# A change to a kernel

A Trainium2 kernel in Tile. Each change is traced through the code before it is run; then its result is given, and at the end why.

## The inputs

From the reference program:

~~~python
D_MODEL = 1024
BATCH = 1
SEQ = 1024
DEPTH = 1
D_FF = 2816
CONV_K = 4
CHUNK = 64
EPS = 1e-6
GDN_HEADS = 8
GDN_HEAD_DIM = 128
GDN_W = GDN_HEADS * GDN_HEAD_DIM
SSM_HEADS = 16
SSM_HEAD_DIM = 64
SSM_GROUPS = 2
SSM_STATE = 128
SSM_W = SSM_HEADS * SSM_HEAD_DIM
SSM_BC_W = 2 * SSM_GROUPS * SSM_STATE
MIX_W = GDN_W + SSM_W
IN_W = 4 * GDN_W + 2 * GDN_HEADS + 2 * SSM_W + SSM_BC_W + SSM_HEADS
DT_MIN = 0.001
DT_MAX = 0.1
A_MIN = 1.0
A_MAX = 16.0
kernel_name = "hybrid_gdn_mamba2_macaron"
_drawn_inputs = setup_inputs
def setup_inputs(seed: int = 0) -> dict:
    key = jax.random.key(seed)
    ks = jax.random.split(key, 23)
    f32 = jnp.float32
    def dense(k, shape, fan_in):
        return jax.random.normal(k, shape, f32) * (fan_in ** -0.5)
    def gain(k, shape):
        return 1.0 + 0.02 * jax.random.normal(k, shape, f32)
    def dt_bias(k, n):
        dt = jnp.exp(jax.random.uniform(k, (DEPTH, n), f32, math.log(DT_MIN), math.log(DT_MAX)))
        return dt + jnp.log(-jnp.expm1(-dt))
    def a_log(k, n):
        return jnp.log(jax.random.uniform(k, (DEPTH, n), f32, A_MIN, A_MAX))
    return {
        "x": jax.random.normal(ks[0], (BATCH, SEQ, D_MODEL), f32),
        "ffn1_norm": gain(ks[1], (DEPTH, D_MODEL)),
        "ffn1_w_gate": dense(ks[2], (DEPTH, D_MODEL, D_FF), D_MODEL),
        "ffn1_w_up": dense(ks[3], (DEPTH, D_MODEL, D_FF), D_MODEL),
        "ffn1_w_down": dense(ks[4], (DEPTH, D_FF, D_MODEL), D_FF),
        "mix_norm": gain(ks[5], (DEPTH, D_MODEL)),
        "w_in": dense(ks[6], (DEPTH, D_MODEL, IN_W), D_MODEL),
        "gdn_conv_w": dense(ks[7], (DEPTH, CONV_K, 3 * GDN_W), CONV_K),
        "gdn_a_log": a_log(ks[8], GDN_HEADS),
        "gdn_dt_bias": dt_bias(ks[9], GDN_HEADS),
        "gdn_norm_w": gain(ks[10], (DEPTH, GDN_HEAD_DIM)),
        "ssm_conv_w": dense(ks[11], (DEPTH, CONV_K, SSM_W + SSM_BC_W), CONV_K),
        "ssm_conv_b": 0.02 * jax.random.normal(ks[12], (DEPTH, SSM_W + SSM_BC_W), f32),
        "ssm_a_log": a_log(ks[13], SSM_HEADS),
        "ssm_dt_bias": dt_bias(ks[14], SSM_HEADS),
        "ssm_d": 1.0 + 0.1 * jax.random.normal(ks[15], (DEPTH, SSM_HEADS), f32),
        "ssm_norm_w": gain(ks[16], (DEPTH, SSM_W)),
        "w_out": dense(ks[17], (DEPTH, MIX_W, D_MODEL), MIX_W),
        "ffn2_norm": gain(ks[18], (DEPTH, D_MODEL)),
        "ffn2_w_gate": dense(ks[19], (DEPTH, D_MODEL, D_FF), D_MODEL),
        "ffn2_w_up": dense(ks[20], (DEPTH, D_MODEL, D_FF), D_MODEL),
        "ffn2_w_down": dense(ks[21], (DEPTH, D_FF, D_MODEL), D_FF),
        "final_norm": gain(ks[22], (D_MODEL,)),
    }
def setup_inputs(seed=0):
    import zlib
    import numpy as np
    out = dict(_drawn_inputs(seed))
    spreads = {}
    factors = {'ffn1_norm': 5.068,
     'mix_norm': 2.769,
     'gdn_norm_w': 53.665,
     'ssm_conv_b': 19.326,
     'ssm_norm_w': 119.6,
     'ffn2_norm': 28.744,
     'final_norm': 22.579,
     'ssm_d': 39.44}
    for name, (base, spread) in spreads.items():
        noise = np.random.default_rng([zlib.crc32(name.encode()), seed]).standard_normal(out[name].shape)
        drawn = base * np.exp(spread * noise) if base else spread * noise
        out[name] = jnp.asarray(drawn.astype(out[name].dtype))
    for name, factor in factors.items():
        out[name] = (out[name] * factor).astype(out[name].dtype)
    return out
~~~

## The kernel

This version passes the check below. Parts that the changes do not touch are left out, as marked.

~~~python
from contextlib import ExitStack, nullcontext
import numpy as np
import concourse.bacc as bacc
import concourse.bass as bass
import concourse.tile as tile
from concourse import bass_utils, mybir
from concourse._compat import with_exitstack
from concourse.masks import make_identity
F32 = mybir.dt.float32
F32R = mybir.dt.float32r
I32 = mybir.dt.int32
BF16 = mybir.dt.bfloat16
AF = mybir.ActivationFunctionType
ALU = mybir.AluOpType
AX = mybir.AxisListType
PSUM = bass.MemoryType.PSUM
DRAM = bass.MemoryType.DRAM
P = 128
L = 1024
D = 1024
NB = L // P
NK = D // P
D_FF = 2816
NF2 = D_FF // 256
EPS = 1e-6
GH = 8
SH = 16
NG = GH + SH
DOWN_STEPS = [(i, min(2, NF2 - i)) for i in range(0, NF2, 2)]
COL_Q, COL_K, COL_V, COL_GZ = 0, 1024, 2048, 3072
COL_BA = 4096
COL_SZ = 4112
COL_XS = 5136
COL_B = 6160
COL_C = 6416
COL_DT = 6672
NEG = -1.0e30
@with_exitstack
def kernel_body(
    ctx: ExitStack, tc: tile.TileContext,
    x, ffn1_norm, ffn1_w_gate, ffn1_w_up, ffn1_w_down, mix_norm, w_in,
    gdn_conv_w, gdn_a_log, gdn_dt_bias, gdn_norm_w,
    ssm_conv_w, ssm_conv_b, ssm_a_log, ssm_dt_bias, ssm_d, ssm_norm_w, w_out,
    ffn2_norm, ffn2_w_gate, ffn2_w_up, ffn2_w_down, final_norm, out,
):
    nc = tc.nc
    V, A, G, T = nc.vector, nc.scalar, nc.gpsimd, nc.tensor
    ps = ctx.enter_context(tc.tile_pool(name="ps", bufs=1, space=PSUM))
    dram = ctx.enter_context(tc.tile_pool(name="dram", bufs=1, space=DRAM))
    const = ctx.enter_context(tc.tile_pool(name="const", bufs=1))
    wp = ctx.enter_context(tc.tile_pool(name="wp", bufs=2))
    ha = ctx.enter_context(tc.tile_pool(name="ha", bufs=1, reuse_waits="tile"))
    PS_BUFS = {"pj": 3, "mx": 2, "sc": 2, "oo": 1}
    def psum(tag):
        return ps.tile([P, 512], F32, name="ps_" + tag, tag=tag, bufs=PS_BUFS[tag])
    x_v = x[0].rearrange("(b p) d -> p b d", p=P)
    out_v = out[0].rearrange("(b p) d -> p b d", p=P)
    x_scr = dram.tile([P, NB, D], F32, name="x_scr")
    z_scr = [dram.tile([P, L], F32, name=f"z_scr{i}") for i in range(GH)]
# ... lines 60 to 66 stand in the diff
    ident = const.tile([P, P], F32, name="ident")
    make_identity(nc, ident)
    triu = const.tile([P, P], F32, name="triu")
    G.memset(triu, 1.0)
    G.affine_select(out=triu, in_=triu, compare_op=ALU.is_ge, fill=0.0, base=0,
                    pattern=[[1, P]], channel_multiplier=-1)
    ones = const.tile([P, P], F32, name="ones")
    G.memset(ones, 1.0)
    cols = const.tile([P, 96 + 48 + 12 + 9 + 24], F32, name="cols")
    cw_g = cols[:, 0:96].rearrange("p (t c) -> p t c", t=4)
    cw_s = cols[:, 96:144].rearrange("p (t c) -> p t c", t=4)
    cb_s = cols[:, 144:156]
    nw = cols[:, 156:165]
    nrm = [cols[:, 165 + 8 * i:173 + 8 * i] for i in range(3)]
    def load_cols(pool):
        st = pool.tile([96, P], F32, name="colst", tag="q")
        st2 = pool.tile([93, P], F32, name="colst2", tag="q")
        G.dma_start(out=st, in_=gdn_conv_w[0].rearrange("t (c p) -> (t c) p", p=P))
        G.dma_start(out=st2[0:48], in_=ssm_conv_w[0].rearrange("t (c p) -> (t c) p", p=P))
        G.dma_start(out=st2[48:60], in_=ssm_conv_b[0].rearrange("(c p) -> c p", p=P))
        G.dma_start(out=st2[60:61], in_=gdn_norm_w)
        G.dma_start(out=st2[61:69], in_=ssm_norm_w[0].rearrange("(c p) -> c p", p=P))
        for i, w in enumerate((ffn1_norm, mix_norm, ffn2_norm)):
            G.dma_start(out=st2[69 + 8 * i:77 + 8 * i], in_=w[0].rearrange("(c p) -> c p", p=P))
        pc = psum("mx")
        T.transpose(pc[:, 0:96], st, ident[0:96, 0:96])
        last = T.transpose(pc[:, 96:189], st2, ident[0:93, 0:93])
        return last, V.tensor_copy(cols, pc[:, 0:189])
    def rsqrt_into(pool, y, v, tag):
        n = v.shape[1]
        V.tensor_scalar(out=y.bitcast(I32), in0=v.bitcast(I32), scalar1=-0.5,
                        scalar2=1597463007.0, op0=ALU.mult, op1=ALU.add)
        t = pool.tile([P, n], F32, name="rs_t", tag=tag)
        for _ in range(3):
            V.scalar_tensor_tensor(out=t, in0=y, scalar=-0.5, in1=v, op0=ALU.mult, op1=ALU.mult)
            V.tensor_tensor(out=t, in0=t, in1=y, op=ALU.mult)
            V.scalar_tensor_tensor(out=y, in0=t, scalar=1.5, in1=y, op0=ALU.add, op1=ALU.mult)
    def mm3(o, wh, wl, mh, ml, first, last):
        T.matmul(o, lhsT=wh, rhs=mh, start=first, stop=False)
        T.matmul(o, lhsT=wh, rhs=ml, start=False, stop=False)
        return T.matmul(o, lhsT=wl, rhs=mh, start=False, stop=last)
    def wsplit(pool, st, tag):
        sh = list(st.shape)
        hi = pool.tile(sh, F32R, name="whi" + tag, tag="whi" + tag)
        lo = pool.tile(sh, F32R, name="wlo" + tag, tag="wlo" + tag)
        for j in range(2):
            if sh[1] < NK:
                n = sh[1] // 2
                sl = (slice(None), slice(j * n, (j + 1) * n))
            else:
                sl = (slice(None), slice(None), slice(j * P, (j + 1) * P))
            A.copy(out=hi[sl], in_=st[sl])
            V.tensor_tensor(out=lo[sl], in0=st[sl], in1=hi[sl].bitcast(F32), op=ALU.subtract)
        return hi, lo
    def load_cols_w(w, c0, c1=None):
        st = wp.tile([P, NK, 256], F32, name="wst", tag="wst")
        wv = w.rearrange("(k p) c -> p k c", p=P)
        if c1 is None:
            nc.sync.dma_start(out=st, in_=wv[:, :, c0:c0 + 256])
        else:
            nc.sync.dma_start(out=st[:, :, 0:P], in_=wv[:, :, c0:c0 + P])
            nc.sync.dma_start(out=st[:, :, P:2 * P], in_=wv[:, :, c1:c1 + P])
        return wsplit(wp, st, "")
    def load_rows_w(pool, w, r0, tag):
        st = wp.tile([P, 2, D], F32, name="wst", tag="wst")
        nc.sync.dma_start(out=st, in_=w[r0:r0 + 256].rearrange("(c p) d -> p c d", p=P))
        return wsplit(pool, st, tag)
    def blocks(pool, name):
        t = [pool.tile([P, D], F32, name=name, tag=f"x{b}") for b in range(NB)]
        return t
    def rms_stats(pool, xt, b0, nb, junk):
        ss = pool.tile([P, nb], F32, name="ss")
        for i in range(nb):
            A.activation(out=junk, in_=xt[b0 + i], func=AF.Square, accum_out=ss[:, i:i + 1])
        v = pool.tile([P, nb], F32, name="ssv")
        V.tensor_scalar(out=v, in0=ss, scalar1=1.0 / D, scalar2=EPS, op0=ALU.mult, op1=ALU.add)
        r = pool.tile([P, nb], F32, name="rstd")
        rsqrt_into(pool, r, v, "rst")
        return r
    def normalise(half, pool, xt, tags=None, jtag=None):
# ... lines 147 to 164 left out
    def normalise_pairs(pool, xt, jtag):
        junk = ha.tile([P, 2, D], BF16, name="junk2", tag=jtag)
        sums = [pool.tile([P, 2], F32, name="ss") for _ in range(2)]
# ... lines 168 to 245 left out
    A_GROUPS = ((3, 2, 1, 5), (4, 7, 6))
# ... lines 247 to 278 left out
        prod(H, bank, st, m, True)
        if t is not None:
            A.copy(out=t, in_=bank)
            st[f"m{m}"] = t
    def first_products(pool, H, ops):
        for st in ops:
            open_bank(H, st, "c21", 2, pool.tile([P, 512], F32, name="m2f"))
            prod(H, st["c21"], st, 4, False)
        for st in ops:
            open_bank(H, st, "c12", 3, pool.tile([P, 512], F32, name="m3", tag="q"))
    def gate_up_all(pool, H, w_gate, w_up, scr, raws, ops, last, work, tail, side):
        todo = [(p, w) for p in range(NF2) for w in (w_gate, w_up)]
        loads = todo[4:]
        def wtile(gate, name):
            return work.tile([P, 512], F32, name=name, tag="sg" if gate else "mu", bufs=8 if gate else 3)
        def next_load():
            raws.pop(0)
            if loads:
                pn, wn = loads.pop(0)
                raws.append(a_load(wn, pn))
        for c, m in (("c22", 6), ("c11", 7)):
            for j, st in enumerate(ops):
                open_bank(H, st, c, m, wtile(True, f"m{m}"), ("pj", "oo")[j])
            if m == 6:
                for st in ops:
                    prod(H, st["c12"], st, 5, False)
        s12, s21 = (wtile(True, name) for name in ("sg12", "sg21"))
        nxt = [{}]
        def gated(o, bank, j):
            if j == 0:
                return A.activation(out=o, in_=bank, func=AF.Silu)
            return V.tensor_tensor(out=o, in0=bank, in1=o, op=ALU.mult)
        with tc.issue_after(last[0].ins), tc.issue_after(last[1].ins):
            for j, st in enumerate(ops):
                q, pp = st["m3"], st["m2"]
                V.tensor_tensor(out=q, in0=q, in1=pp, op=ALU.subtract)
                V.tensor_tensor(out=pp, in0=st["c21"], in1=q, op=ALU.add)
                V.tensor_tensor(out=pp, in0=pp, in1=st["c12"], op=ALU.subtract)
                if j == 0:
                    gated(s12, st["c12"], 0)
                    silu = gated(s21, st["c21"], 0)
                    grp = a_ops(pool, *((raws[0], m, nxt[0]) for m in A_GROUPS[0]))
        with tc.issue_after(silu.ins), tc.issue_after(grp[0].ins), tc.issue_after(grp[1].ins):
            grp = a_ops(pool, *((raws[0], m, nxt[0]) for m in A_GROUPS[1]))
        next_load()
        with tc.issue_after(grp[1].ins):
            gated(s12, ops[1]["c12"], 1)
            gated(s21, ops[1]["c21"], 1)
            for st in ops:
                V.tensor_tensor(out=st["m2"], in0=st["m7"], in1=st["m2"], op=ALU.add)
                V.tensor_tensor(out=st["m6"], in0=st["m6"], in1=st["m3"], op=ALU.add)
        for st in ops:
            open_bank(H, st, "c1", 1, None, "sc")
        def first_hid(after):
            with tc.issue_after(after[1].ins):
                for j, st in enumerate(ops):
                    pp, r = st["m2"], st["m6"]
                    V.tensor_tensor(out=pp, in0=st["c1"], in1=pp, op=ALU.add)
                    V.tensor_tensor(out=r, in0=st["c1"], in1=r, op=ALU.add)
                    if j == 0:
                        A.activation(out=pp, in_=pp, func=AF.Silu)
                        A.activation(out=r, in_=r, func=AF.Silu)
                        s11, s22 = pp, r
                V.tensor_tensor(out=s11, in0=pp, in1=s11, op=ALU.mult)
                V.tensor_tensor(out=s22, in0=r, in1=s22, op=ALU.mult)
                hid_store(work, scr, 0, s12, s22, s11, s21)
        sg = None
        for i, (p, w) in enumerate(todo):
            if i < 2:
                continue
            gate = w is w_gate
            st = nxt.pop(0)
            if i + 1 < len(todo):
                nxt.append({})
            def prep(grp):
                if nxt:
                    made = a_ops(pool, *((raws[0], m, nxt[0]) for m in A_GROUPS[grp]))
                    if i == 2 and grp == 0:
                        first_hid(made)
                    with ExitStack() as pins:
# ... lines 359 to 365 stand in the diff
                if raws and grp == 1:
                    next_load()
            def wt(name):
                return wtile(gate, name)
            open_bank(H, st, "c12", 3, pool.tile([P, 512], F32, name="m3", tag="q"))
            open_bank(H, st, "c21", 2, wt("m2"))
            open_bank(H, st, "c11", 1, wt("m1"))
            q, pp, r = st["m3"], st["m2"], st["m1"]
            V.tensor_tensor(out=q, in0=q, in1=pp, op=ALU.subtract)
            V.tensor_tensor(out=r, in0=r, in1=q, op=ALU.add)
            prod(H, st["c12"], st, 5, False)
            prep(0)
            prod(H, st["c21"], st, 4, False)
            V.tensor_tensor(out=pp, in0=st["c21"], in1=q, op=ALU.add)
            V.tensor_tensor(out=pp, in0=pp, in1=st["c12"], op=ALU.subtract)
            if gate:
                s12, s21 = wt("sg12"), wt("sg21")
                A.activation(out=s12, in_=st["c12"], func=AF.Silu)
                A.activation(out=s21, in_=st["c21"], func=AF.Silu)
            else:
                s11, s12, s21, s22 = sg
                V.tensor_tensor(out=s12, in0=st["c12"], in1=s12, op=ALU.mult)
                V.tensor_tensor(out=s21, in0=st["c21"], in1=s21, op=ALU.mult)
            prod(H, st["c11"], st, 7, False)
            V.tensor_tensor(out=pp, in0=st["c11"], in1=pp, op=ALU.add)
            open_bank(H, st, "c22", 6, None)
            prep(1)
            V.tensor_tensor(out=r, in0=st["c22"], in1=r, op=ALU.add)
            if gate:
                A.activation(out=pp, in_=pp, func=AF.Silu)
                A.activation(out=r, in_=r, func=AF.Silu)
                sg = pp, s12, s21, r
            else:
                V.tensor_tensor(out=s11, in0=pp, in1=s11, op=ALU.mult)
                V.tensor_tensor(out=s22, in0=r, in1=s22, op=ALU.mult)
                hid_store(work, scr, p, s12, s22, s11, s21)
    HID_OPS = {1: (0, 3, ALU.add), 2: (2, 3, ALU.add), 3: (0,), 4: (3,), 5: (0, 1, ALU.add),
               6: (2, 0, ALU.subtract), 7: (1, 3, ALU.subtract)}
    W_OPS = {1: (0, 3, ALU.add), 2: (0,), 3: (1, 3, ALU.subtract), 4: (2, 0, ALU.subtract), 5: (3,),
             6: (0, 1, ALU.add), 7: (2, 3, ALU.add)}
    DOWN_ORDER = (3, 2, 5, 4, 1, 6, 7)
    BANKS_A, BANKS_B = ("pj", "pj", "pj", "oo"), ("sc", "sc", "mx", "mx")
    def hid_store(work, scr, p, *blk):
        for m in DOWN_ORDER:
            x, *y = HID_OPS[m]
            t = blk[x]
            if y:
                t = work.tile([P, 512], F32, name="hs", tag="hs", bufs=5)
                V.tensor_tensor(out=t, in0=blk[x], in1=blk[y[0]], op=y[1])
            i = p - p % 2
            nc.sync.dma_start(out=scr[m, i][:, p - i], in_=t)
    class Down:
        def __init__(self, w_down, scr, tail):
            self.tail = tail
            self.wv = w_down.rearrange("(p j r) d -> r j p d", j=2, r=P)
            self.scr = scr
            self.todo = [(m, i, n) for m in DOWN_ORDER for i, n in DOWN_STEPS]
            self.ready, self.cnt = [], 0
            self.keep = {}
            self.side = iter(())
        def block(self, m, blk, i, n, raw):
            first, tags = {0: (2, ("h3", "h4", "h5")), 3: (3, ("h0", "h1", "h2"))}.get(blk, (None, None))
            if first is None or m == 7:
                t = raw[:, 0:n]
            else:
                if m == first and i % 4 == 0:
                    self.keep[blk, i // 4] = ha.tile([P, 2, 2, 512], F32, name=f"keep{blk}", tag=tags[i // 4])
                t = self.keep[blk, i // 4][:, i % 4 // 2, 0:n]
                if m != first:
                    return t
            nc.sync.dma_start(out=t, in_=self.wv[:, blk // 2, i:i + n, blk % 2 * 512:(blk % 2 + 1) * 512])
            return t
        def prep(self):
            if self.cnt % 2:
                next(self.side, None)
            if not self.todo:
                return
            m, i, n = self.todo.pop(0)
            c, self.cnt = self.cnt, self.cnt + 1
            raw = wp.tile([P, 2, 2, 512], F32, name="wst", tag="wst")
            x, *y = W_OPS[m]
            src = self.block(m, x, i, n, raw[:, 0])
            other = self.block(m, y[0], i, n, raw[:, 1]) if y else None
            hraw = hbp[0].tile([P, 2, 512], F32, name="hraw", tag=f"b{3 + c % 3}")
            nc.sync.dma_start(out=hraw[:, 0:n], in_=self.scr[m, i])
            if y:
                V.tensor_tensor(out=raw[:, 0, 0:n], in0=src, in1=other, op=y[1])
                src = raw[:, 0, 0:n]
            w = wp.tile([P, 2, 2, 512], F32R, name="wd", tag=("whi", "wlo")[c % 2])
            th = "b3" if self.tail > 3 and not self.todo else f"b{c % 3}"
            h = hbp[0].tile([P, 2, 2, 512], F32R, name="hid", tag=th)
            split(h[:, 0, 0:n], h[:, 1, 0:n], hraw[:, 0:n])
            self.last = split2(w[:, 0, 0:n], w[:, 1, 0:n], src)
            self.ready.append((h, w, n))
    def down_all(dtmp, xt, x_src, dn, before_last, first_done, early, done):
        def temps(name, pool, tags):
            ts = [pool.tile([P, 2, 512], F32, name=name, tag=tag) for tag in tags]
            return [ts[i // 2][:, i % 2] for i in range(4)]
        def product(bank, h, w, n, i, first, last):
            bs = slice(i * P, (i + 1) * P)
            for k in range(n):
                hh, hl, wh, wl = h[:, 0, k, bs], h[:, 1, k, bs], w[:, 0, k], w[:, 1, k]
                T.matmul(bank, lhsT=hh, rhs=wh, start=first and k == 0, stop=False, skip_group_check=True)
                T.matmul(bank, lhsT=hh, rhs=wl, start=False, stop=False, skip_group_check=True)
                m = T.matmul(bank, lhsT=hl, rhs=wh, start=False, stop=last and k == n - 1, skip_group_check=True)
            return m
        def acc(o, bank, other=None, scale=0.5):
            V.scalar_tensor_tensor(out=o, in0=bank, scalar=scale, in1=o if other is None else other,
                                   op0=ALU.mult, op1=ALU.add)
        def half(ts):
            return [xt[4 - 4 * (ts // 2) + i][:, ts % 2 * 512:(ts % 2 + 1) * 512] for i in range(4)]
        x11, x12, x21, x22 = (half(ts) for ts in range(4))
        fresh = {3: "A", 2: "B", 1: "A", 6: "B"}
        cur = {}
        end = len(DOWN_STEPS) - 1
        for m in DOWN_ORDER:
            if m == 2:
                for b in range(NB):
                    nc.sync.dma_start(out=xt[b], in_=x_src[:, b])
            if m in fresh:
                cur[fresh[m]] = [psum(t) for t in (BANKS_A if fresh[m] == "A" else BANKS_B)]
            banks = cur["A" if m in (3, 5, 1, 7) else "B"]
            steps = []
            for s, (_, n) in enumerate(DOWN_STEPS):
                h, w, _ = dn.ready.pop(0)
                dn.prep()
                if m == 7 and not dn.todo and before_last:
                    before_last.pop()()
                steps.append((h, w, n, s))
                if m == 7 and end - dn.tail < s < end:
                    continue
                for i in range(4):
                    with tc.issue_after(mm.ins) if i and len(steps) > 1 else nullcontext():
                        for h, w, n, z in steps:
                            mm = product(banks[i], h, w, n, i, m in fresh and z == 0, z == end)
                    if m == 7 and s == end:
                        acc(x11[i], banks[i])
                        done(i)
                steps = []
            if m == 3:
                m3 = temps("m3", dtmp, ("m0", "m1"))
                for i in range(4):
                    A.mul(out=m3[i], in_=banks[i], mul=0.5)
            elif m == 2:
                m2 = temps("m2", ha, ("h6", "h7"))
                for i in range(4):
                    A.mul(out=m2[i], in_=banks[i], mul=0.5)
                    V.tensor_tensor(out=m3[i], in0=m3[i], in1=m2[i], op=ALU.subtract)
            elif m == 5:
                for i in range(4):
                    acc(m2[i], banks[i], m3[i], -0.5)
                    acc(x12[i], banks[i])
                    V.tensor_tensor(out=x11[i], in0=x11[i], in1=m2[i], op=ALU.add)
                    V.tensor_tensor(out=x22[i], in0=x22[i], in1=m3[i], op=ALU.add)
            elif m == 4:
                for i in range(4):
                    acc(x11[i], banks[i])
                    acc(x21[i], banks[i])
            elif m == 1:
                for i in range(4):
                    acc(x22[i], banks[i])
            elif m == 6:
                for i in range(4):
                    acc(x22[i], banks[i])
                first_done()
                for i in range(4):
                    early(i)
    win = w_in[0]
    w_seq = []
    for un in range(4):
        if un % 2 == 0:
# ... lines 537 to 543 stand in the diff
    def prefetch():
        if w_seq:
            w_ready.append(load_cols_w(win, *w_seq.pop(0)))
    def next_w():
# ... lines 548 to 554 stand in the diff
        for c in chunks:
            raw = raws.tile([P, 2, NK, P], F32, name="wraw")
            for j, c0 in enumerate(((COL_K, COL_Q), (COL_V, COL_GZ))[c % 2]):
                nc.sync.dma_start(out=raw[:, j], in_=win_v[:, :, c0 + (c // 2 + NESTED) * P:c0 + (c // 2 + NESTED + 1) * P])
            a11, a12, a21, a22 = (raw[:, j, 4 * i:4 * i + 4].rearrange("p k c -> p (k c)")
                                  for j in range(2) for i in range(2))
            def unit(m, src):
                parts = [raws.part(dt) for dt in (F32R, F32R)]
                split(*parts, src)
                for i, t in enumerate(parts):
                    nc.sync.dma_start(out=wu_scr[c][:, IN_ORDER.index(m), i], in_=t.bitcast(F32))
            def summed(x, y, op):
                t = raws.tmp.tile([P, 512], F32, name="wsum", tag="m2f")
                V.tensor_tensor(out=t, in0=x, in1=y, op=op)
                return t
            yield
            unit(1, a11)
            yield
            unit(2, a12)
            yield
            unit(4, a22)
            s1 = summed(a21, a22, ALU.add)
            yield
            unit(5, s1)
            yield
            s2 = summed(s1, a11, ALU.subtract)
            unit(6, s2)
            yield
            unit(3, summed(a12, s2, ALU.subtract))
            yield
            unit(7, summed(a11, a21, ALU.subtract))
    class RawPool:
        def __init__(self, pool, tmp, parts):
            self.pool, self.tmp, self.parts = pool, tmp, parts
        def tile(self, shape, dt, name):
            return self.pool.tile(shape, dt, name=name)
        def part(self, dt):
            if self.parts:
                return self.pool.tile([P, 512], dt, name="wunit", bufs=4)
            return self.tmp.tile([P, 512], dt, name="wunit", tag="q")
    gates_w = []
    def load_gates_w():
        gw = wp.tile([P, NK, 64], F32R, name="gw", tag="wst")
        gates_w.append(gw)
        st = wp.tile([P, NK, 32], F32, name="gst", tag="wst")
        wv = win.rearrange("(k p) c -> p k c", p=P)
        nc.sync.dma_start(out=st[:, :, 0:16], in_=wv[:, :, COL_BA:COL_BA + 16])
        nc.sync.dma_start(out=st[:, :, 16:32], in_=wv[:, :, COL_DT:COL_DT + 16])
        A.copy(out=gw[:, :, 0:32], in_=st)
        V.tensor_tensor(out=gw[:, :, 32:64], in0=st, in1=gw[:, :, 0:32].bitcast(F32), op=ALU.subtract)
    def ffn_pools(c):
        hbp[:] = [c.enter_context(tc.tile_pool(name="hb", bufs=1, reuse_waits="tile"))]
        return c.enter_context(tc.tile_pool(name="np", bufs=1, reuse_waits="tile"))
    class NormPool:
        def __init__(self, pool):
            self.pool = pool
        def tile(self, shape, dt, name, tag=None, bufs=None):
            tag = tag or name
            return self.pool.tile(shape, dt, name=name, tag=tag, bufs=bufs or (4 if tag == "q" else 2))
    def start_rest(pool, H, w_gate, w_up, raws, ops):
        def f(n):
            if n == 0:
                first_products(pool, H, ops)
            a_start(pool, raws, ops, 2 + n)
            if n == 1:
                raws[:] = [a_load(w, 1) for w in (w_gate, w_up)]
        return f
    def gate_up_phase(n, npool, H, w_gate, w_up, w_down, raws, ops, last):
        dn = Down(w_down, hid_scr[n], (2, 4)[n])
        with tc.tile_pool(name=f"work{n}", bufs=1, side="right", reuse_waits="tile") as work:
            with tc.tile_pool(name=f"side{n}", bufs=1, reuse_waits="tile") as sp:
                side = win_units(RawPool(sp, npool, True), range(UP_CHUNKS)) if n == 0 else iter(())
                gate_up_all(npool, H, w_gate, w_up, hid_scr[n], raws, ops, last, work, [dn.prep, dn.prep], side)
                for _ in side:
                    pass
        return dn
    with ExitStack() as c1:
        npool = NormPool(ffn_pools(c1))
        H = {}
        with tc.tile_pool(name="x1", bufs=1, side="right", reuse_waits="tile") as xp, \
                tc.tile_pool(name="keep", bufs=1, side="right", reuse_waits="tile") as kp:
# ... lines 636 to 687 left out
        with tc.tile_pool(name="dtmp0", bufs=1, reuse_waits="tile") as dtmp, \
                tc.tile_pool(name="side", bufs=1, reuse_waits="tile") as sp:
            dn.side = win_units(RawPool(sp, npool, False), range(UP_CHUNKS, len(wu_scr)))
# ... lines 691 to 725 left out
    beta = gp.tile([P, NB, GH], F32, name="beta")
# ... lines 727 to 730 left out
    negeg = gp.tile([P, NB, GH], F32, name="negeg")
# ... lines 732 to 742 left out
    with tc.tile_pool(name="gtmp", bufs=1, side="right", reuse_waits="tile") as tp:
        bias = tp.tile([P, NG], F32, name="gbias")
        nc.sync.dma_start(out=bias[:, 0:GH], in_=gdn_dt_bias[0].partition_broadcast(P))
        nc.sync.dma_start(out=bias[:, GH:NG], in_=ssm_dt_bias[0].partition_broadcast(P))
        alog = tp.tile([P, NG], F32, name="alog")
        gw = gates_w[0]
        nc.sync.dma_start(out=alog[:, 0:GH], in_=gdn_a_log[0].partition_broadcast(P))
        nc.sync.dma_start(out=alog[:, GH:NG], in_=ssm_a_log[0].partition_broadcast(P))
# ... lines 751 to 770 left out
        e1 = tp.tile([P, NB, GH], F32, name="e1")
        A.activation(out=e1, in_=gt[:, :, 0:GH], func=AF.Exp, scale=-1.0)
# ... lines 773 to 775 left out
        V.tensor_tensor(out=av, in0=gt[:, :, GH:32],
# ... lines 777 to 793 left out
        V.tensor_copy(dtn, sp[:, :, GH:NG])
# ... lines 795 to 811 left out
        A.activation(out=negeg, in_=gc[:, :, 0:GH], func=AF.Exp)
        V.tensor_scalar(out=negeg, in0=negeg, scalar1=-1.0, scalar2=None, op0=ALU.mult)
        V.tensor_tensor(out=dxe, in0=dtn, in1=wend[:, :, GH:NG], op=ALU.mult)
# ... lines 815 to 824 left out
    def token_sums(pool, sq, dst):
# ... lines 826 to 831 left out
        scr = dram.tile([4, 256], F32, name="row_scr", bufs=2)
# ... lines 833 to 862 left out
    for un in range(4):
        grp = un // 2
        if un % 2 == 0:
            if grp > 0:
                wa = next_w()
                bt = gp.tile([P, L], F32, name="bt", tag="xst", bufs=2)
                conv_silu(s1, wa, 0, cw_s, 8 + grp, bt, bias=cb_s[:, 8 + grp:9 + grp])
            ct = s1.tile([P, L], F32, name="ct")
            conv_silu(s1, wa, 1, cw_s, 10 + grp, ct, bias=cb_s[:, 10 + grp:11 + grp])
# ... lines 872 to 912 left out
        def state():
# ... lines 914 to 919 left out
            else:
                for i in range(4):
                    hh = GH + 4 * un + i
# ... lines 923 to 926 left out
        def decays(b):
            md = s2p.tile([P, 4, 2, P], F32, name="md", bufs=4)
            bs2 = slice(b * P, (b + 2) * P)
            nc.sync.dma_start(out=md, in_=g_scr[GH + 4 * un:GH + 4 * un + 4, bs2]
# ... lines 931 to 936 left out
            for i in range(4):
                hh = GH + 4 * un + i
# ... lines 939 to 945 left out
        for b0 in range(0, NB, 4):
# ... lines 947 to 957 left out
            def inter(n, c, *heads):
                b, py, _, cte, _ = pairs[n]
# ... lines 960 to 966 left out
            with tc.issue_after(first.ins):
                inter(1, 1, 1, 2, 3)
                inter(1, 0, 0, 1, 2, 3)
                for b, py, md, _, _ in reversed(pairs):
# ... lines 971 to 975 left out
            for b, py, *_ in pairs:
# ... lines 977 to 989 left out
        if un % 2 == 1:
            sv = const.tile([P, NB], F32, name=f"sv{grp}")
            token_sums(s1, sq, sv)
            V.tensor_scalar(out=sv, in0=sv, scalar1=1.0 / 512.0, scalar2=EPS, op0=ALU.mult, op1=ALU.add)
            rg = const.tile([P, NB], F32, name=f"rg{grp}")
# ... lines 995 to 997 left out
    def out_load(grp):
        nat = natp.tile([P, NB, 256], F32, name="nat")
        nc.sync.dma_start(out=nat, in_=mix_scr[grp])
        zg = natp.tile([P, 2, L], F32, name="zg")
        for j in range(2):
            nc.sync.dma_start(out=zg[:, j], in_=z_scr[2 * grp + j])
# ... lines 1004 to 1061 left out
    def unit_load(s):
        if s < 7 * len(wu_scr):
            c, i = divmod(s, 7)
            u = slots[s % 4]
            nc.sync.dma_start(out=u.bitcast(F32), in_=wu_scr[c][:, i])
# ... lines 1067 to 1130 left out
    with ExitStack() as cg:
        g1 = cg.enter_context(tc.tile_pool(name="gdn1", bufs=1, reuse_waits="tile"))
        g2 = cg.enter_context(tc.tile_pool(name="gdn2", bufs=2, reuse_waits="tile"))
        def k_part(h, kt):
# ... lines 1135 to 1137 left out
            for half in range(2):
# ... lines 1139 to 1142 left out
                for i in range(4):
# ... lines 1144 to 1146 left out
                    if h == GH - 1:
# ... lines 1148 to 1164 left out
        for h in range(GH):
            hl = h % 2
            if h < GH - 1:
# ... lines 1168 to 1171 left out
            if h < NESTED:
# ... lines 1173 to 1176 left out
                if h == NESTED - 1:
# ... lines 1178 to 1188 left out
                if h == NESTED - 1:
                    other_token_tiles()
            else:
                if h == NESTED:
# ... lines 1193 to 1202 left out
                if h < GH - 1:
# ... lines 1204 to 1206 left out
                if h < GH - 1:
# ... lines 1208 to 1220 left out
            (G if h == GH - 1 else nc.sync).dma_start(out=z_scr[h], in_=zc)
            if h < NESTED:
# ... lines 1223 to 1225 left out
            for b0 in range(0, NB, 2):
                pg = psum("mx")
                b2 = slice(b0, b0 + 2)
                for i in range(2):
                    bs = slice((b0 + i) * P, (b0 + i + 1) * P)
                    with tc.issue_after(tile_end.ins) if h == GH - 1 else nullcontext():
# ... lines 1232 to 1241 left out
            if h == GH - 1:
                with tc.issue_after(moved[5].ins):
                    ready1 = group_prep(1)
            fs_u = dram.tile([4, NB, 32, 32], F32, name="fs_u", bufs=2)
# ... lines 1246 to 1267 left out
            fs_x = dram.tile([4, NB, 32, 32], F32, name="fs_x", bufs=2)
# ... lines 1269 to 1491 left out
    with tc.tile_pool(name="dtmp1", bufs=1, reuse_waits="tile") as dtmp:
# ... lines 1493 to 1512 left out
~~~

## The check

Each version is built for the chip and then run in the instruction-level simulator with its race detector on. The run must end, and the outputs must be finite and agree with the reference within bounds. A version can fail by a data race, a semaphore race, a deadlock, NaN or inf, wrong values, a read of memory that it has not written, or a refusal by the build. The simulator fills memory that was never written with NaN and refuses most reads of bytes that still belong to an earlier tile. Tile gives a tile its slot at its first write; tiles of one tag take their slots in the order in which the code first writes them, while other ready work may be reordered; a deadlock over slots is found when the kernel is built.

## Change 1, to the kernel above

~~~diff
--- before.py
+++ after.py
@@ -60,7 +60,7 @@
     hid_scr = [{(m, i): dram.tile([P, c, 512], F32, name=f"hid_scr{n}_{m}_{i}")
                 for m in range(1, 8) for i, c in DOWN_STEPS} for n in range(2)]
     g_scr = dram.tile([NG, L], F32, name="g_scr")
-    wu_scr = [dram.tile([P, 7, 2, 512], F32, name=f"wu_scr{i}") for i in range(2 * (GH - 4))]
+    wu_scr = [dram.tile([P, 7, 2, 512], F32, name=f"wu_scr{i}") for i in range(2 * (GH - 3))]
     t_scr = {m: dram.tile([P, 2, 4, 512], F32, name=f"t_scr{m}") for m in (4, 5, 6, 7)}
     mix_scr = [dram.tile([P, NB, 256], F32, name=f"mix_scr{i}") for i in range(4)]
     ssm_scr = [dram.tile([P, 2, L], F32, name=f"ssm_scr{i}") for i in range(4)]
@@ -359,7 +359,7 @@
                         if i == 4:
                             for e in made:
                                 pins.enter_context(tc.issue_after(e.ins))
-                        for _ in range(0 if i < 4 else 2 if grp and i % 3 == 1 else 1):
+                        for _ in range(0 if i < 4 else 2 if grp and i % 3 else 1):
                             next(side, None)
                 elif tail:
                     tail.pop(0)()
@@ -537,7 +537,7 @@
             w_seq.append((COL_B + un // 2 * P, COL_C + un // 2 * P))
         w_seq.append((COL_XS + un * 256, None))
         w_seq.append((COL_SZ + un * 256, None))
-    for h in range(4):
+    for h in range(3):
         w_seq.append((COL_Q + h * P, COL_K + h * P))
         w_seq.append((COL_V + h * P, COL_GZ + h * P))
     w_ready = []
@@ -548,7 +548,7 @@
         w = w_ready.pop(0)
         prefetch()
         return w
-    NESTED, UP_CHUNKS = 4, 6
+    NESTED, UP_CHUNKS = 3, 6
     IN_ORDER = (1, 6, 2, 5, 7, 3, 4)
     win_v = win.rearrange("(k p) c -> p k c", p=P)
     def win_units(raws, chunks):
~~~

### Trace

1. Hunks.
   - Hunk 1: `wu_scr` grows from 8 to 10 DRAM tiles of [P, 7, 2, 512].
   - Hunk 2: the extra `next(side, None)` in group 1 runs for `i % 3` of 1 or 2, not only 1.
   - Hunk 3: `w_seq` carries three GDN heads instead of four, 16 entries instead of 18.
   - Hunk 4: `NESTED` goes from 4 to 3, and `UP_CHUNKS` stays 6. This moves the columns read by `win_units` and the head split in the GDN loop.

2. Column indices. The load reads `c0 + (c // 2 + NESTED) * P`. Chunk 0 is head 3, chunk 5 is head 5, chunk 9 is 4 + 3 = head 7. Eight heads exist, so the last slice of Q ends at 1024 and that of GZ at 4096. Ten chunks cover heads 3 to 7, two each, and `w_seq` covers heads 0 to 2. Indices are in bounds and every head is served once.

3. Cost of a chunk in `win_units`. The body has seven `yield`s. Work before the first is the raw load; after the seventh comes `unit(7, ...)`, which runs when the generator is resumed again. So n chunks need 7n + 1 resumptions to be fully written.

4. Gate-up side, chunks 0 to 5. They need 43 resumptions. `prep` takes the `if nxt` branch for i = 2 to 20, and counts from i = 4, giving 17 trips.
   - Before: 17 for group 0, 17 + 6 for group 1, total 40.
   - After: the extra falls on 4, 5, 7, 8, 10, 11, 13, 14, 16, 17, 19, 20, so 17 + 17 + 12 = 46.
   
   Past 43, `next(side, None)` returns None harmlessly. `for _ in side: pass` in `gate_up_phase` would also finish any rest. All of `wu_scr[0..5]` is written.

5. Slots under the faster pace. Could two steps in one trip jam `wunit` (4 buffers) or `wraw` (1)? Each unit writes two parts and stores both on the sync queue; a reuse waits on stores issued earlier, and a new `wraw` waits on arithmetic issued earlier. At i = 4, the only pinned trip, 4 % 3 = 1 gave two steps before too. No wait points forward in the printed code.

6. Down side, chunks 6 to 9. `range(UP_CHUNKS, len(wu_scr))` is now range(6, 10): four chunks, 29 resumptions needed. Formerly range(6, 8) needed 15. How many does `Down.prep` give? It resumes only on `if self.cnt % 2`.
   - `todo` holds 7 × 6 = 42 entries.
   - At i = 21 `nxt` is empty, so `tail.pop(0)()` runs `dn.prep` twice, with `cnt` 0 and 1; `side` is still `iter(())`.
   - `down_all` makes 42 more calls. The first 40 enter with `cnt` 2 to 41, of which 3, 5, ..., 41 are odd: 20 resumptions.
   - The last two enter with `cnt` = 42, even, and `todo` empty, so they return without advancing.

7. State after 20 resumptions. Numbers 1 to 7 are chunk 6, 8 to 14 chunk 7, 15 to 21 chunk 8. Resumption 20 stops at chunk 8's sixth yield. Units 1, 2, 4, 5 and 6 of chunk 8 are stored; units 3 and 7 are not. Chunk 9 is never even loaded. The old 15 fitted into the same 20, so that version needed no finishing loop here.

8. Is the remainder driven elsewhere? Lines 691 to 725, after `dn.side` is set, are left out. The printed lines show no loop over `dn.side` like the one over `side`. An extra `dn.prep` call would not help, since `cnt` rests at 42.

9. The reader. `unit_load` runs under `if s < 7 * len(wu_scr)`, now s < 70, and does `in_=wu_scr[c][:, i]`. With `IN_ORDER = (1, 6, 2, 5, 7, 3, 4)`, chunk 8's unit 7 sits at i = 4, s = 60, and unit 3 at i = 5, s = 61. Chunk 9 is s = 63 to 69. No printed store reaches these bytes, so the DMA would take unwritten DRAM into the matmul weights of head 7.

10. Other places. How the changed parity of `NESTED` meets `hl = h % 2` lies in lines left out and is not judged. Temporaries `m2f` (2 buffers) still suffice: `s1` is last read forming `s2`, before the third sum.

11. Weighing. The shortage of nine resumptions holds on every schedule, and its first effect would be a read of never-written `wu_scr` at s = 60. NaN in the products would come only afterwards. A finishing loop in the omitted lines is the only visible way out. The forecast is a read of unwritten memory.

Verdict before the run: it reads memory that it has not written, or goes out of bounds (chance of passing: 19 in 100).

### Result

The version produced NaN or inf.

~~~text
NonfiniteError: wu_scr8_171 has 131072 nan elements, 100%
~~~

## Trying a fix

Steps 6, 7 and 9 found this fault. `wu_scr8_171` is chunk 8's scratch, and 131072 elements are 128 × 2 × 512, one unpacked unit such as unit 7. `Down.prep` must supply 29 resumptions; resuming on every call does, ending near the old last resumption.

~~~diff
--- before.py
+++ after.py
@@ -437,6 +437,5 @@
             return t
         def prep(self):
-            if self.cnt % 2:
-                next(self.side, None)
+            next(self.side, None)
             if not self.todo:
                 return
~~~

The 40 calls that enter with `cnt` 2 to 41 now each resume `side`, against 29 needed; the last store comes at `cnt` 30, where the old 15th odd call came at 31. No tile is added. Denser use of `q`, `m2f` and `wraw` waits only on earlier instructions. The run already reached chunk 8's read, but head 7's part and the later phases are untested with `NESTED` at 3, so a hidden fault there remains possible. Chance of passing: 77 in 100.

The patched version passed the check.

The run confirms that 42 resumptions, for 29 needed, complete the scratch; it does not test a chip, where the patched version was not run. The patch cures the fault and gives up only the idle call between resumptions. "No tile is added" is false: chunk 9's `wraw` and further `wunit` and `m2f` tiles are now allocated, though no new tag. "The run already reached chunk 8's read" is likely, since the message names no instruction.

## Why change 1 failed

A generator writes only what its resumptions reach; the rule comes from the code. Before the change the down phase needed 15 resumptions and was given 20, so the missing finishing loop did no harm.

On a chip the failing version would load stale DRAM as weights of head 7 (not run).

The trace in hindsight. Steps 6 and 7 decided it, and step 9 named the bytes. These steps hold.

Step 11 put the read of unwritten memory first. The run reported that same memory as NaN, since the fill is NaN, so the place agrees, though the kind of failure reported is NaN or inf and not the kind that was forecast.

Step 8 rested on lines left out; the result settles that no hidden loop finished chunk 8 before its read. Step 10 left the parity of `NESTED` open; the patched version also has 3, so it does no harm there. The pass also agrees with step 5 on the slots of the gate-up side. Step 5 did not judge the down side, where the pass shows that a resumption on each `prep` call jams no slot either.

To carry over. When a change adds work to a generator that other loops resume step by step, recount the resumptions needed against those given in each phase. Check separately whether a loop drains the rest before the results are read.
